# A change to a kernel

A Trainium2 kernel in Tile for eight cores. Each change is traced through the code before it is run; then its result is given, and at the end why.

## The inputs

From the reference program:

~~~python
D_MODEL = 1024
BATCH = 1
SEQ = 1024
DEPTH = 1
CHUNK = 64
EPS = 1e-6
D_MIX = D_MODEL
CONV_K = 4
SSD_HEADS = 8
SSD_HEAD_DIM = 64
SSD_DIM = SSD_HEADS * SSD_HEAD_DIM
SSD_GROUPS = 2
SSD_STATE = 128
SSD_CONV_DIM = SSD_DIM + 2 * SSD_GROUPS * SSD_STATE
ATT_HEADS = 4
ATT_KV_HEADS = 2
ATT_HEAD_DIM = 64
ATT_DIM = ATT_HEADS * ATT_HEAD_DIM
ATT_KV_DIM = ATT_KV_HEADS * ATT_HEAD_DIM
WINDOW = 128
WIN_CHUNKS = WINDOW // CHUNK
GDN_HEADS = 4
GDN_HEAD_K = 64
GDN_HEAD_V = 64
GDN_KDIM = GDN_HEADS * GDN_HEAD_K
GDN_DIM = GDN_HEADS * GDN_HEAD_V
GDN_CONV_DIM = 2 * GDN_KDIM + GDN_DIM
FF = ((8 * D_MODEL // 3 + 255) // 256) * 256
IN_SIZES = (ATT_DIM, ATT_KV_DIM, ATT_KV_DIM,
            SSD_DIM, SSD_CONV_DIM, SSD_HEADS,
            GDN_CONV_DIM, GDN_DIM, GDN_HEADS, GDN_HEADS)
IN_COLS = sum(IN_SIZES)
kernel_name = "hybrid_ssd_swa_gdn_sandwich_block"
_drawn_inputs = setup_float32
def setup_float32(seed: int = 0) -> dict:
    key = jax.random.key(0)
    ks = jax.random.split(key, 24)
    L = DEPTH
    def nrm(k, shape, scale):
        return jax.random.normal(k, shape, jnp.float32) * scale
    def gain(k, shape):
        return 1.0 + 0.05 * jax.random.normal(k, shape, jnp.float32)
    def dt_bias_init(k, shape):
        u = jax.random.uniform(k, shape, jnp.float32, math.log(1e-3), math.log(1e-1))
        dtv = jnp.exp(u)
        return dtv + jnp.log(-jnp.expm1(-dtv))
    def a_log_init(k, shape):
        return jnp.log(jax.random.uniform(k, shape, jnp.float32, 1.0, 16.0))
    return {
        "x": nrm(ks[0], (BATCH, SEQ, D_MODEL), 1.0),
        "pre_mix_norm": gain(ks[1], (L, D_MODEL)),
        "post_mix_norm": gain(ks[2], (L, D_MODEL)),
        "pre_ffn_norm": gain(ks[3], (L, D_MODEL)),
        "post_ffn_norm": gain(ks[4], (L, D_MODEL)),
        "w_in": nrm(ks[5], (L, D_MODEL, IN_COLS), D_MODEL ** -0.5),
        "w_out": nrm(ks[6], (L, D_MIX, D_MODEL), D_MIX ** -0.5),
        "attn_sinks": nrm(ks[7], (L, ATT_HEADS), 0.5),
        "ssd_conv_w": nrm(ks[8], (L, CONV_K, SSD_CONV_DIM), CONV_K ** -0.5),
        "ssd_conv_b": nrm(ks[9], (L, SSD_CONV_DIM), 0.01),
        "ssd_dt_bias": dt_bias_init(ks[10], (L, SSD_HEADS)),
        "ssd_A_log": a_log_init(ks[11], (L, SSD_HEADS)),
        "ssd_D": 1.0 + 0.1 * jax.random.normal(ks[12], (L, SSD_HEADS), jnp.float32),
        "ssd_norm_w": gain(ks[13], (L, SSD_DIM)),
        "gdn_conv_w": nrm(ks[14], (L, CONV_K, GDN_CONV_DIM), CONV_K ** -0.5),
        "gdn_dt_bias": dt_bias_init(ks[15], (L, GDN_HEADS)),
        "gdn_A_log": a_log_init(ks[16], (L, GDN_HEADS)),
        "gdn_norm_w": gain(ks[17], (L, GDN_HEAD_V)),
        "ffn_w_gate": nrm(ks[18], (L, D_MODEL, FF), D_MODEL ** -0.5),
        "ffn_w_up": nrm(ks[19], (L, D_MODEL, FF), D_MODEL ** -0.5),
        "ffn_w_down": nrm(ks[20], (L, FF, D_MODEL), FF ** -0.5),
    }
def setup_float32(seed=0):
    import zlib
    import numpy as np
    out = dict(_drawn_inputs(seed))
    spreads = {}
    factors = {'attn_sinks': 64.0,
     'ssd_conv_b': 5.464,
     'gdn_dt_bias': 34.68,
     'gdn_norm_w': 3.663,
     'gdn_A_log': 8.0}
    for name, (base, spread) in spreads.items():
        noise = np.random.default_rng([zlib.crc32(name.encode()), seed]).standard_normal(out[name].shape)
        drawn = base * np.exp(spread * noise) if base else spread * noise
        out[name] = __import__('jax').numpy.asarray(drawn.astype(out[name].dtype))
    for name, factor in factors.items():
        out[name] = (out[name] * factor).astype(out[name].dtype)
    return out
def setup_inputs():
    return {k: jnp.asarray(v).astype(jnp.bfloat16) for k, v in setup_float32(0).items()}
~~~

## The kernel

This version passes the check below. Parts that the changes do not touch are left out, as marked.

~~~python
import numpy as np
import ml_dtypes
import concourse.bass as bass
import concourse.tile as tile
from concourse import mybir
BF = mybir.dt.bfloat16
F32 = mybir.dt.float32
ACT = mybir.ActivationFunctionType
ALU = mybir.AluOpType
AX = mybir.AxisListType
EPS = 1e-6
NEG = -30000.0
GROUPS = [list(range(8))]
NK = 8
# ... lines 15 to 18 left out
def _tables():
# ... lines 20 to 43 left out
    pct = np.zeros((8, 128, 80), np.float32)
# ... lines 45 to 51 left out
def kernel(tc: tile.TileContext, ins: dict, outs: list) -> None:
# ... lines 53 to 58 left out
    pct_d = nc.inline_tensor(pct_np, name="pct")
    V, S, G, PE = nc.vector, nc.scalar, nc.gpsimd, nc.tensor
    from contextlib import ExitStack
    with ExitStack() as es:
# ... lines 63 to 65 left out
        PSB = {"ps": 4, "gz": 4}
        def ps(shape, dt=F32, tag="ps"):
            cnt[0] += 1
            return PSP.tile(shape, dt, tag=tag, name=f"ps{cnt[0]}", bufs=PSB[tag])
        def T(shape, dt=BF, name=None, tag=None, bufs=1):
            cnt[0] += 1
            return P.tile(shape, dt, name=f"{name or 't'}_{cnt[0]}", tag=tag or name or f"t{cnt[0]}", bufs=bufs)
# ... lines 73 to 75 left out
        win = ins["w_in"][0].rearrange("(k p) c -> p k c", p=128)
        wg1 = slot("wg1")
        g1 = wg1[:, 0:6144].rearrange("p (k c) -> p k c", k=8)
        g1z = wg1[:, 6144:8192].rearrange("p (k c) -> p k c", k=8)
        xo = T([128, 1024], name="xo")
        xp = T([128, 1024], name="xp")
        wba = T([128, NK, 16], name="wba")
        scl = T([128, 36], name="scl")
# ... lines 84 to 89 stand in the diff
        wz = T([128, 512], name="th", bufs=3)
        sp_pid = nc.sync.partition_id()
        nc.sync.dma_start(out=xo[:], in_=x[0, bass.ds(sp_pid * 128, 128), :])
        nc.sync.dma_start(out=xp[:], in_=x[0, bass.ds(((sp_pid + 7) % 8) * 128, 128), :])
# ... lines 94 to 99 stand in the diff
        S.preload_act_table_set("natural_log_exp_and_others")
        nc.sync.dma_start(out=pct[:], in_=pct_d[bass.ds(sp_pid, 1), :, :].rearrange("a p f -> (a p) f"))
        nc.sync.dma_start(out=wba[:, :, 0:8], in_=win[:, :, 3080:3088])
        nc.sync.dma_start(out=wba[:, :, 8:16], in_=win[:, :, 2048:2056])
# ... lines 104 to 110 stand in the diff
        ws1 = slot("ws1")
        s1 = ws1[:, 0:8192].rearrange("p (k c) -> p k c", k=8)
        nc.sync.dma_start(out=s1[:, :, 512:768], in_=win[:, :, 1536:1792])
        nc.sync.dma_start(out=cbr[0:1, :], in_=ins["ssd_conv_b"][:, :])
        nc.sync.dma_start(out=g1[:, :, 0:256], in_=win[:, :, 2056:2312])
        nc.sync.dma_start(out=s1[:, :, 0:512], in_=win[:, :, 1024:1536])
        nc.sync.dma_start(out=s1[:, :, 768:1024], in_=win[:, :, 1792:2048])
        nc.sync.dma_start(out=g1z, in_=win[:, :, 2824:3080])
        V.memset(prb[:], 0.0)
        nc.sync.dma_start(out=scl[:, 28:36], in_=ins["ssd_D"][0, :].partition_broadcast(128))
# ... lines 121 to 128 stand in the diff
        nc.sync.dma_start(out=prb[40:44, :], in_=ins["ssd_norm_w"][0, :].rearrange("(a b) -> a b", b=128))
        nc.sync.dma_start(out=prb[44:45, 0:64], in_=ins["gdn_norm_w"][:, :])
        nc.sync.dma_start(out=prb[44:45, 64:128], in_=ins["gdn_norm_w"][:, :])
        pmb = T([128, 1024], name="pmb")
        nc.sync.dma_start(out=pmb[:], in_=ins["post_mix_norm"][0, :].partition_broadcast(128))
        wo_ = slot("wout")
        wout = wo_[:, 0:8192].rearrange("p (k c) -> p k c", k=8)
        wod = ins["w_out"][0].rearrange("(k p) c -> p k c", p=128)
        for k in range(0, 8, 4):
            nc.sync.dma_start(out=wout[:, k:k + 4, :], in_=wod[:, k:k + 4, :])
        wgd = ins["ffn_w_gate"][0].rearrange("(k p) c -> p k c", p=128)
        wud = ins["ffn_w_up"][0].rearrange("(k p) c -> p k c", p=128)
        wdd = ins["ffn_w_down"][0].rearrange("(k p) c -> p k c", p=128)
# ... lines 142 to 158 left out
        ident = cst[:, 0:128]
# ... lines 160 to 167 left out
        V.memset(hsel[:], 0.0)
        V.memset(hsel[0:64, 0:1], 1.0)
        V.memset(hsel[64:128, 1:2], 1.0)
# ... lines 171 to 177 stand in the diff
            return S.activation(dst, tmp, ACT.Exp, scale=-0.5)
        def warm(pw, n):
            for _ in range(n):
                PE.matmul(pw[:], lhsT=wz[:, 0:128], rhs=wz[:], start=True, stop=True)
        ssq = T([128, 2], F32, name="ssq")
        rst = T([128, 2], F32, name="rst")
        lnv = T([128, 2], F32, name="lnv")
        hTo = T([128, NK, 256], name="hTo")
        dgb = T([128, 7168], name="dg")
        dg = dgb[:].rearrange("p (t c) -> p t c", c=128)
        dgg = dgb[:, 0:3072].rearrange("p (i b c) -> p i b c", i=4, c=128)
        dgs = dgb[:, 3072:7168].rearrange("p (i b c) -> p i b c", i=4, c=128)
        prmT = T([128, 64], F32, name="prmT")
        pw = ps([128, 512], tag="gz")
# ... lines 192 to 198 stand in the diff
        def diag_v(n):
            for _ in range(n):
                i, b = kd.pop(0)
                V.tensor_scalar(dgg[:, i, b, :], identh, pwg[:, i, b:b + 1], None, op0=ALU.mult)
        def diag_p(d, w_, b):
            G.tensor_tensor(d[:, :, b, :], idb, w_[:, :, b:b + 1].to_broadcast([128, 4, 128]), op=ALU.mult)
        kd = [(i, b) for b in (2, 3) for i in range(4)]
# ... lines 206 to 221 stand in the diff
            for k in range(4):
                kk = hf * 4 + k
                PE.matmul(pt[:, k, :], lhsT=xx[:, kk * 128:(kk + 1) * 128], rhs=dr[i][:], start=True, stop=True)
# ... lines 225 to 252 stand in the diff
        neg = T([128, 12], F32, name="neg")
# ... lines 254 to 276 stand in the diff
        da = T([128, 12], F32, name="da")
        V.scalar_tensor_tensor(da[:], sp[:], -1.0, an[:], op0=ALU.mult, op1=ALU.mult)
# ... lines 279 to 282 left out
        def decay_rr(lo):
            r2 = T([128, 2, 4, 128], name="rr", bufs=2)
            for z, eng in ((1, G), (0, V)):
                eng.tensor_tensor(r2[:, z], mle.unsqueeze(1).to_broadcast([128, 4, 128]),
                                  dah[:, z, lo:lo + 4].unsqueeze(2).to_broadcast([128, 4, 128]), op=ALU.mult)
            rrt[lo] = r2
        def decay_pe(lo):
            pe = ps([128, 4, 128])
            PE.matmul(pe[:], lhsT=ident, rhs=negm.unsqueeze(1).to_broadcast([128, 4, 128]), start=True, stop=False)
            for z in range(2):
# ... lines 293 to 299 stand in the diff
        def gconv_e(lo):
            S.copy(gT[:, lo:lo + 2, :], pg[lo][:])
        def gconv_a(lo):
            pc[lo] = ps([128, 2, 128])
            for t in (lo, lo + 1):
                blk = gcol[t] // 128
                for i in range(4):
                    PE.matmul(pc[lo][:, t - lo, :], lhsT=dgg[:, i, blk, :], rhs=gT[:, t, i:i + 128], start=(i == 0), stop=(i == 3))
        def gconv_t(lo):
            th[lo] = T([128, 2, 128], F32, name="th", bufs=3)
            S.activation(th[lo][:], pc[lo][:], ACT.Tanh)
        def gconv_m(lo, dst):
            V.scalar_tensor_tensor(dst, th[lo][:], 1.0, pc[lo][:], op0=ALU.add, op1=ALU.mult)
# ... lines 313 to 332 stand in the diff
        gconv_m(0, gq[:, 0:2, :])
        sq = T([128, 4, 128], name="sq")
        V.tensor_tensor(sq[:, 0:2], gq[:, 0:2], gq[:, 0:2], op=ALU.mult)
        pkk = [ps([128, 2, 128]) for _ in range(2)]
        for hh in range(4):
            o_, t = (hh % 2) * 64, hh // 2
            PE.matmul(pkk[hh % 2][:, t, :], lhsT=gq[o_:o_ + 64, t, :], rhs=gq[o_:o_ + 64, t, :], start=True, stop=True)
        pn = ps([128, 4], tag="gz")
# ... lines 341 to 343 left out
        AN = T([128, 4, 128], name="AN")
        ANr = T([128, 4, 128], F32, name="f2k", bufs=3)
# ... lines 346 to 353 stand in the diff
        V.reciprocal(r2k[:], ns[:, 0:4])
        dneg = T([128, 4], F32, name="dneg")
        V.scalar_tensor_tensor(dneg[:], r2k[:], -1.0, beta[:], op0=ALU.mult, op1=ALU.mult)
        for hh in (0, 2):
            V.tensor_scalar(AN[:, hh, :], ANr[:, hh, :], dneg[:, hh:hh + 1], None, op0=ALU.mult)
        for hh in (1, 3):
            S.activation(AN[:, hh, :], ANr[:, hh, :], ACT.Copy, scale=dneg[:, hh:hh + 1])
        rn = T([128, 8], F32, name="rn")
        mhalf = T([128, 4], F32, name="mhalf")
# ... lines 363 to 369 stand in the diff
        for t_ in TP:
            V.tensor_copy(t_[:, 0:512].rearrange("p (h c) -> p h c", h=4), ident.unsqueeze(1).to_broadcast([128, 4, 128]))
        def bc4(a):
            return a.unsqueeze(2).to_broadcast([128, 4, 64])
        def bc8(a):
            return a.unsqueeze(2).to_broadcast([128, 8, 64])
        sT = T([128, 8, 131], name="sT")
        sxb = T([128, 8, 128], name="sxb")
        sx, sB, sC = sxb[:, 0:4], sxb[:, 4:6], sxb[:, 6:8]
        Es = T([128, 8, 128], name="Es")
# ... lines 380 to 392 left out
        def ps_a(lo, j):
            if j == 0:
                pp[lo] = ps([128, 2, 131])
            t = lo + j
            for k in range(NK):
                PE.matmul(pp[lo][:, j, :], lhsT=s1[:, k, t * 128:t * 128 + 128], rhs=hTo[:, k, 125:256], start=(k == 0), stop=(k == NK - 1))
        def ps_e(lo, eng):
            (S.copy if eng is S else V.tensor_copy)(sT[:, lo:lo + 2, :], pp[lo][:])
        def ps_c(lo):
            sc[lo] = ps([128, 2, 128])
            for j in range(2):
                t = lo + j
                PE.matmul(sc[lo][:, j, :], lhsT=cbr[0:1, t * 128:t * 128 + 128], rhs=hrow[0:1, :], start=True, stop=False)
                for i in range(4):
                    PE.matmul(sc[lo][:, j, :], lhsT=dgs[:, i, t, :], rhs=sT[:, t, i:i + 128], start=False, stop=(i == 3))
        def ps_t(lo):
            th[lo] = T([128, 2, 128], F32, name="th", bufs=3)
            S.activation(th[lo][:], sc[lo][:], ACT.Tanh)
        def ps_m(lo):
            V.scalar_tensor_tensor(sxb[:, lo:lo + 2, :], th[lo][:], 1.0, sc[lo][:], op0=ALU.add, op1=ALU.mult)
        hold = {}
        def st_kv_T():
# ... lines 415 to 418 left out
        def st_kv_e():
            S.copy(kqv[:, 0:8], hold["pkq"][:].rearrange("p t (h d) -> p (t h) d", h=2))
        def st_kv_s():
# ... lines 422 to 425 left out
        def st_kv_g():
# ... lines 427 to 434 left out
            hold["pq"] = ps([128, 2, 128], BF)
# ... lines 436 to 439 left out
        def st_E(lo):
            pE[lo] = decay_pe(lo)
        def st_Ee(lo):
            S.activation(Es[:, lo:lo + 4, :], pE[lo][:], ACT.Exp)
        def st_T(lo):
            if lo == 4:
                hold["ptb"] = ps([128, 2, 128], BF)
                for t in range(2):
                    PE.transpose(hold["ptb"][:, t, :], sB[:, t, :], ident)
            else:
                hold[lo] = ps([128, 2, 128], BF)
                for t in range(2):
                    PE.transpose(hold[lo][:, t, :], sx[:, lo + t, :], ident)
        def st_Te(lo):
            if lo == 4:
                S.copy(Bt[:], hold["ptb"][:])
            else:
                S.copy(xt_[:, lo * 2:lo * 2 + 4, :], hold[lo][:].rearrange("p t (h d) -> p (t h) d", h=2))
        def st_x(lo):
            h = slice(lo * 2, lo * 2 + 4)
            V.tensor_tensor(xdt[:, h, :], xt_[:, h, :], bc4(sp[:, h]), op=ALU.mult)
            V.tensor_tensor(xdec[:, h, :], xdt[:, h, :], bc4(ex[:, 1, h]), op=ALU.mult)
        def st_state():
# ... lines 463 to 465 left out
        def st_state_e():
# ... lines 467 to 469 left out
        def st_ssend():
# ... lines 471 to 474 left out
        szs = T([128, 512], name="szs")
        szg = T([128, 256], name="szg")
        mix = T([128, 1024], name="mix")
        mixT = T([128, NK, 128], name="mixT")
        def z_p(nm, w_, lo, n, ks):
            if ks[0] == 0:
                hold[nm] = ps([128, 512])
            for k in ks:
                PE.matmul(hold[nm][:, 0:n], lhsT=hTo[:, k, 128:256], rhs=w_[:, k, lo:lo + n], start=(k == 0), stop=(k == NK - 1))
        def z_t(nm, n):
            hold[nm + "t"] = T([128, 512], F32, name="f2k", bufs=3)
            S.activation(hold[nm + "t"][:, 0:n], hold[nm][:, 0:n], ACT.Tanh, scale=0.5)
        def z_m(nm, dst, n):
# ... lines 488 to 509 stand in the diff
                if stages:
                    for f in stages.pop(0):
                        f()
# ... lines 513 to 516 left out
        for k in range(7):
            b = 1 << k
            bank = []
            for hf in range(2):
                pz = ps([128, 3, 128], tag="gz")
# ... lines 522 to 554 left out
            fill()
        WU = T([128, 2, 4, 64], name="WU")
        gsend32 = T([128, 192], F32, name="gsend")
        gsend = gsend32[:].bitcast(BF)
        gsM = gsend[:, 0:128].rearrange("p (t d) -> p t d", t=2)
        gsN = gsend32[:, 64:192].rearrange("p (t d) -> p t d", t=2)
        pmn = ps([128, 2, 2, 64], tag="gz")
        for t in range(2):
            pwu = ps([128, 2, 128], tag="gz")
            for c in range(2):
# ... lines 565 to 571 stand in the diff
                PE.matmul(pmn[o_:o_ + 64, t, 0, :], lhsT=WU[:, 0, hh, :], rhs=kdt[:, hh, :], start=True, stop=True)
# ... lines 573 to 579 stand in the diff
            (recv,) = cc.sems
            inc = cc.remote_dma_broadcast_einops(grecv32[:], gsend32[:], remote_sem=recv, repeat="R p f -> S p R f")
            cc.wait_inc(recv, inc, acquire=[grecv32[:]])
# ... lines 583 to 635 stand in the diff
            for k in range(NK):
                PE.matmul(pv[:, t, :], lhsT=hTo[:, k, t * 128:(t + 1) * 128], rhs=a1[:, k, 384:512], start=(k == 0), stop=(k == NK - 1))
# ... lines 638 to 640 left out
        for g in range(2):
            p_ = ps([128, 2, 256])
            PE.matmul(p_[:].rearrange("p j k -> p (j k)"), lhsT=ident, rhs=attb[:, g * 512:g * 512 + 512], start=True, stop=False)
            for j in range(2):
                PE.matmul(p_[:, j, :], lhsT=qsb[g * 64:g * 64 + 64, j, :], rhs=ksb[g * 64:g * 64 + 64, :], start=False, stop=(j == 1))
# ... lines 646 to 648 left out
        es_ = T([128, 4], F32, name="es_")
        den = T([128, 4], F32, name="den")
        psb = T([128, 4, 256], name="xp")
        def at_mx(g):
            V.tensor_reduce(mx[:, 2 * g:2 * g + 2], pss[g][:], axis=AX.X, op=ALU.max)
        def at_nm():
            V.tensor_tensor(mx[:], mx[:], scl[:, 24:28], op=ALU.max)
            V.tensor_scalar(nmx[:], mx[:], -1.0, None, op0=ALU.mult)
            V.tensor_tensor(es_[:], scl[:, 24:28], mx[:], op=ALU.subtract)
        def at_exp(h):
            S.activation(psb[:, h, :], pss[h // 2][:, h % 2, :], ACT.Exp, bias=nmx[:, h:h + 1], accum_out=den[:, h:h + 1])
        pTT = T([128, 8, 128], name="junk")
        def at_T():
            hold["ptp"] = ps([128, 8, 128], BF)
            for h in range(4):
                for t in range(2):
                    PE.transpose(hold["ptp"][:, h * 2 + t, :], psb[:, h, t * 128:(t + 1) * 128], ident)
        def at_Te(e, sl):
            (S.copy if e is S else V.tensor_copy)(pTT[:, sl], hold["ptp"][:, sl])
# ... lines 668 to 673 left out
        def at_m():
            V.tensor_tensor(den[:], den[:], es_[:], op=ALU.add)
            V.reciprocal(den[:], den[:])
            V.tensor_tensor(mix[:, 0:256].rearrange("p (h d) -> p h d", h=4), hold["po"][:],
                            den[:].unsqueeze(2).to_broadcast([128, 4, 64]), op=ALU.mult)
        def at_mT():
            hold["pmt0"] = ps([128, 2, 128], BF)
            for k in range(2):
# ... lines 682 to 688 stand in the diff
        Wc = T([128, 8, 8], F32, name="Wc")
        tm = T([128, 8, 8], F32, name="tm")
        Rs = T([128, 8, 8], F32, name="Rs")
        G.memset(Rs[:, 7, :], 0.0)
        G.tensor_tensor(tm[:], tot, pct[:, 56:64].unsqueeze(2).to_broadcast([128, 8, 8]), op=ALU.mult)
        for c in range(6, -1, -1):
            G.tensor_tensor(Rs[:, c, :], Rs[:, c + 1, :], tm[:, c + 1, :], op=ALU.add)
        G.tensor_tensor(Rs[:], Rs[:], pct[:, 64:72].unsqueeze(2).to_broadcast([128, 8, 8]), op=ALU.add)
        def ss_w():
            S.activation(Wc[:], Rs[:], ACT.Exp)
        scs = {}
        def ss_s(c, eng):
            scs[c] = T([128, 512], name="scs", bufs=3)
            eng.tensor_tensor(scs[c][:].rearrange("p (h d) -> p h d", h=8), srecv[:, c, 0:512].rearrange("p (h d) -> p h d", h=8),
                              Wc[:, c, :].unsqueeze(2).to_broadcast([128, 8, 64]), op=ALU.mult)
        def ss_p(cs):
            if cs[0] == 0:
                hold["ppv"] = ps([128, 512], tag="gz")
            for c in cs:
                PE.matmul(hold["ppv"][:], lhsT=ident, rhs=scs[c][:], start=(c == 0), stop=(c == 6))
# ... lines 709 to 711 left out
        def ss_yd():
            hold["pyd"] = ps([128, 8, 64])
# ... lines 714 to 721 stand in the diff
            G.tensor_tensor(eas.rearrange("p (h d) -> p h d", h=8), szs[:].rearrange("p (h d) -> p h d", h=8), bc8(ex[:, 0, 0:8]), op=ALU.mult)
        def ss_gy():
            G.tensor_tensor(ysz, ysum[:], szs[:], op=ALU.mult)
        def ss_yo():
            hold["pyo"] = ps([128, 2, 256])
            for g in range(2):
                PE.matmul(hold["pyo"][:, g, :], lhsT=sC[:, g, :], rhs=Pv[:, g * 256:g * 256 + 256], start=True, stop=True)
        yo = T([128, 512], F32, name="f2k", bufs=3)
# ... lines 730 to 736 stand in the diff
            sl = slice(g * 256, g * 256 + 256)
            V.tensor_tensor(yo[:, sl], hold["pyo"][:, g, :], eas[:, sl], op=ALU.mult)
            V.tensor_tensor(g_[:, sl], yo[:, sl], ysz[:, sl], op=ALU.add)
        def ss_q(g):
            sl = slice(g * 256, g * 256 + 256)
            S.activation(jk[:, sl], g_[:, sl], ACT.Square, accum_out=gssS[:, g:g + 1])
# ... lines 743 to 747 left out
        def ss_mT():
            hold["pmt1"] = ps([128, 4, 128])
            for k in range(4):
                PE.matmul(hold["pmt1"][:, k, :], lhsT=g_[:, k * 128:k * 128 + 128], rhs=drs[k // 2][:], start=True, stop=True)
        def ss_mTe():
            V.tensor_tensor(mixT[:, 2:4, :], hold["pmt1"][:, 0:2, :], prbT[:, 40:42].unsqueeze(2).to_broadcast([128, 2, 128]), op=ALU.mult)
            for k in (2, 3):
# ... lines 755 to 774 stand in the diff
            for hh in range(4):
# ... lines 776 to 830 stand in the diff
        for par in range(2):
            o_ = par * 64
            for t in range(2):
# ... lines 834 to 856 stand in the diff
        pa = [ps([128, 512], tag="gz") for _ in range(2)]
        def oproj(ns_, ks, last=False):
            for n in ns_:
                for k in ks:
                    PE.matmul(pa[n][:], lhsT=mixT[:, k, :], rhs=wout[:, k, n * 512:n * 512 + 512], start=(k == 0), stop=(last and k == ks[-1]))
        oproj([0, 1], [0, 1])
        pmt2 = ps([128, 2, 128], BF)
# ... lines 864 to 872 stand in the diff
        load_gu(4)
        def norm_residual(pa, wb, resid, dst, nm):
            s2 = T([128, 3], F32, name=f"s2{nm}")
            j2 = T([128, 1024], BF, name="junk")
            t2 = T([128, 1024], F32, name="f4k")
            for n in range(2):
                sl = slice(n * 512, n * 512 + 512)
                S.activation(j2[:, sl], pa[n][:], ACT.Square, accum_out=s2[:, n:n + 1])
# ... lines 881 to 884 left out
            for n in range(2):
                sl = slice(n * 512, n * 512 + 512)
# ... lines 887 to 930 left out
        pf = [ps([128, 512], tag="gz") for _ in range(2)]
# ... lines 932 to 943 left out
~~~

## The check

Each version is built for the chip and then run in the instruction-level simulator with its race detector on. The run must end, and the outputs must be finite and agree with the reference within bounds. A version can fail by a data race, a semaphore race, a deadlock, NaN or inf, wrong values, a read of memory that it has not written, or a refusal by the build. The simulator fills memory that was never written with NaN and refuses most reads of bytes that still belong to an earlier tile. Tile gives a tile its slot at its first write; tiles of one tag take their slots in the order in which the code first writes them, while other ready work may be reordered; a deadlock over slots is found when the kernel is built.

## Change 1, to the kernel above

~~~diff
--- before.py
+++ after.py
@@ -84,6 +84,7 @@
         pct = T([128, 80], F32, name="pct")
         cst = T([128, NCST], name="cst")
         prm = T([128, 128], name="prm")
+        prs = T([128, 128], name="prs")
         prb = T([128, 128], name="prb")
         cbr = T([128, 1024], name="junk")
         epsb = T([128, 1], F32, name="epsb")
@@ -94,6 +95,7 @@
         nc.scalar.dma_start(out=cst[:, 0:256], in_=const_d[:, 0:256])
         V.memset(wz[:], 0.0)
         V.memset(prm[:], 0.0)
+        V.memset(prs[:], 0.0)
         V.memset(epsb[:], EPS)
         nc.scalar.dma_start(out=prm[0:24, :], in_=ins["gdn_conv_w"][0].rearrange("a (b c) -> (a b) c", c=128))
         nc.scalar.dma_start(out=prm[24:32, :], in_=ins["pre_mix_norm"][0, :].rearrange("(a b) -> a b", b=128))
@@ -104,7 +106,7 @@
         for (o, nm, n) in ((8, "gdn_dt_bias", 4), (20, "gdn_A_log", 4), (0, "ssd_dt_bias", 8), (12, "ssd_A_log", 8)):
             nc.gpsimd.dma_start(out=scl[:, o:o + n], in_=ins[nm][0, :].partition_broadcast(128))
         nc.sync.dma_start(out=g1[:, :, 256:512], in_=win[:, :, 2312:2568])
-        nc.sync.dma_start(out=prm[32:64, :], in_=ins["ssd_conv_w"][0].rearrange("a (b c) -> (a b) c", c=128))
+        nc.sync.dma_start(out=prs[0:32, :], in_=ins["ssd_conv_w"][0].rearrange("a (b c) -> (a b) c", c=128))
         nc.sync.dma_start(out=cst[:, 256:768], in_=const_d[:, 256:768])
         nc.sync.dma_start(out=g1[:, :, 512:768], in_=win[:, :, 2568:2824])
         nc.sync.dma_start(out=cst[:, 768:NCST], in_=const_d[:, 768:NCST])
@@ -121,8 +123,11 @@
         nc.sync.dma_start(out=scl[:, 24:28], in_=ins["attn_sinks"][0, :].partition_broadcast(128))
         wa1 = slot("wa1")
         a1 = wa1[:, 0:8192].rearrange("p (k c) -> p k c", k=8)
-        for c0 in (0, 512):
-            nc.sync.dma_start(out=a1[:, :, c0:c0 + 512], in_=win[:, :, c0:c0 + 512])
+        for j in range(2):
+            for g in range(2):
+                nc.sync.dma_start(out=a1[:, :, j * 128 + g * 64:j * 128 + g * 64 + 64], in_=win[:, :, (2 * g + j) * 64:(2 * g + j) * 64 + 64])
+        nc.sync.dma_start(out=a1[:, :, 256:512], in_=win[:, :, 256:512])
+        nc.sync.dma_start(out=a1[:, :, 512:1024], in_=win[:, :, 512:1024])
         attb = T([128, 1024], name="attb")
         nc.sync.dma_start(out=attb[:], in_=bias_d[bass.ds(sp_pid, 1), :, :].rearrange("a p f -> (a p) f"))
         nc.sync.dma_start(out=prb[32:40, :], in_=ins["pre_ffn_norm"][0, :].rearrange("(a b) -> a b", b=128))
@@ -171,7 +176,7 @@
         hrow = T([1, 128], name="hrow")
         V.memset(hrow[:], 0.5)
         Zall = T([128, 3584], name="Zall")[:].rearrange("p (k c) -> p k c", k=7)
-        G.memset(Zall, 0.0)
+        V.memset(Zall, 0.0)
         v_pid = nc.vector.partition_id()
         def rsqrt(dst, src, scale, tmp):
             S.activation(tmp, src, ACT.Ln, scale=scale, bias=epsb[:, 0:1])
@@ -192,7 +197,7 @@
         warm(pw, 4)
         pst0 = ps([128, 128], BF, tag="gz")
         PE.transpose(pst0[:], prm[:], ident)
-        V.tensor_copy(prmT[:], pst0[:, 0:64])
+        V.tensor_copy(prmT[:, 0:32], pst0[:, 0:32])
         pwg = prmT[:, 0:24].rearrange("p (i b) -> p i b", i=4)
         pws = prmT[:, 32:64].rearrange("p (i b) -> p i b", i=4)
         idb = identh.unsqueeze(1).to_broadcast([128, 4, 128])
@@ -206,16 +211,14 @@
         junk1 = T([128, 1024], name="x1")
         junk2 = T([128, 1024], name="mix")
         S.activation(junk1[:], xo[:], ACT.Square, accum_out=ssq[:, 1:2])
+        V.scalar_tensor_tensor(junk2[:], xp[:], 1.0, xp[:], op0=ALU.mult, op1=ALU.mult, accum_out=ssq[:, 0:1])
         rsqrt(rst[:, 1:2], ssq[:, 1:2], 1.0 / 1024, lnv[:, 1:2])
-        S.activation(junk2[:], xp[:], ACT.Square, accum_out=ssq[:, 0:1])
         rsqrt(rst[:, 0:1], ssq[:, 0:1], 1.0 / 1024, lnv[:, 0:1])
         dr = {1: T([128, 128], name="dr1"), 0: T([128, 128], name="dr0")}
         V.tensor_scalar(dr[1][:], ident, rst[:, 1:2], None, op0=ALU.mult)
-        diag_v(3)
+        V.tensor_scalar(dr[0][:], ident, rst[:, 0:1], pct[:, 72:73], op0=ALU.mult, op1=ALU.mult)
         for b in (4, 5, 0, 1):
             diag_p(dgg, pwg, b)
-        for b in (4, 5, 0, 1, 2, 3, 6, 7):
-            diag_p(dgs, pws, b)
         def xT(i, hf):
             pt = ps([128, 4, 128])
             xx = (xp, xo)[i]
@@ -225,28 +228,18 @@
             return pt
         def pmw(hf, n):
             return prmT[:, 24 + hf * 4:28 + hf * 4].unsqueeze(2).to_broadcast([128, 4, n])
-        warm(pw, 3)
+        warm(pw, 5)
         pth = [xT(1, 0), xT(1, 1)]
+        ptp_ = [xT(0, 0), xT(0, 1)]
         V.tensor_tensor(hTo[:, 0:4, 128:256], pth[0][:], pmw(0, 128), op=ALU.mult)
-        V.tensor_scalar(dr[0][:], ident, rst[:, 0:1], pct[:, 72:73], op0=ALU.mult, op1=ALU.mult)
         for k in range(4):
             S.activation(hTo[:, 4 + k, 128:256], pth[1][:, k, :], ACT.Copy, scale=prmT[:, 28 + k:29 + k])
-        warm(pw, 1)
-        ptp_ = [xT(0, 0), xT(0, 1)]
+        an = T([128, 12], F32, name="an")
+        S.activation(an[:], scl[:, 12:24], ACT.Exp)
         V.tensor_tensor(hTo[:, 0:4, 0:128], ptp_[0][:], pmw(0, 128), op=ALU.mult)
         pba = ps([128, 16])
         for k in range(NK):
             PE.matmul(pba[:], lhsT=hTo[:, k, 128:256], rhs=wba[:, k, :], start=(k == 0), stop=(k == NK - 1))
-        V.tensor_tensor(hTo[:, 4:8, 0:128], ptp_[1][:], pmw(1, 128), op=ALU.mult)
-        gcol = [256, 384, 0, 128, 512, 640]
-        pg = {}
-        def gproj(lo):
-            pg[lo] = ps([128, 2, 131], tag="gz")
-            for j in range(2):
-                c = gcol[lo + j]
-                for k in range(NK):
-                    PE.matmul(pg[lo][:, j, :], lhsT=g1[:, k, c:c + 128], rhs=hTo[:, k, 125:256], start=(k == 0), stop=(k == NK - 1))
-        gproj(0)
         pre = T([128, 12], F32, name="pre")
         V.tensor_tensor(pre[:, 0:8], pba[:, 8:16], scl[:, 0:8], op=ALU.add)
         V.tensor_tensor(pre[:, 8:12], pba[:, 4:8], scl[:, 8:12], op=ALU.add)
@@ -254,23 +247,35 @@
         V.scalar_tensor_tensor(neg[:], pre[:], -1.0, pre[:], op0=ALU.mult, op1=ALU.min)
         nb = T([128, 4], F32, name="nb")
         V.tensor_scalar(nb[:], pba[:, 0:4], -1.0, 80.0, op0=ALU.mult, op1=ALU.min)
+        V.tensor_tensor(hTo[:, 4:8, 0:128], ptp_[1][:], pmw(1, 128), op=ALU.mult)
+        diag_v(8)
+        gcol = [256, 384, 0, 128, 512, 640]
+        pg = {}
+        def gproj(lo, js=(0, 1), tag="gz"):
+            if 0 in js:
+                pg[lo] = ps([128, 2, 131], tag=tag)
+            for j in js:
+                c = gcol[lo + j]
+                for k in range(NK):
+                    PE.matmul(pg[lo][:, j, :], lhsT=g1[:, k, c:c + 128], rhs=hTo[:, k, 125:256], start=(k == 0), stop=(k == NK - 1))
+        gproj(0)
         u = T([128, 12], F32, name="u")
-        an = T([128, 12], F32, name="an")
-        S.activation(an[:], scl[:, 12:24], ACT.Exp)
+        eb = T([128, 4], F32, name="eb")
         S.activation(u[:], neg[:], ACT.Exp)
-        eb = T([128, 4], F32, name="eb")
+        S.activation(eb[:], nb[:], ACT.Exp)
+        S.preload_act_table_set("natural_log")
         w1 = T([128, 12], F32, name="w1")
         V.tensor_scalar(w1[:], u[:], 1.0, None, op0=ALU.add)
         ln = T([128, 12], F32, name="ln")
-        S.preload_act_table_set("natural_log")
         S.activation(ln[:], w1[:], ACT.Ln)
-        S.activation(eb[:], nb[:], ACT.Exp)
         S.preload_act_table_set("exp_and_others")
         cor = T([128, 12], F32, name="cor")
         V.scalar_tensor_tensor(cor[:], w1[:], -1.0, u[:], op0=ALU.add, op1=ALU.subtract)
         rw1 = T([128, 12], F32, name="rw1")
         V.reciprocal(rw1[:], w1[:])
         V.tensor_tensor(cor[:], cor[:], rw1[:], op=ALU.mult)
+        gT = T([128, 6, 131], name="gT")
+        V.tensor_copy(gT[:, 0:2, :], pg[0][:])
         V.tensor_tensor(ln[:], ln[:], cor[:], op=ALU.subtract)
         sp = T([128, 12], F32, name="sp")
         V.scalar_tensor_tensor(sp[:], pre[:], 0.0, ln[:], op0=ALU.max, op1=ALU.add)
@@ -293,7 +298,6 @@
                 PE.matmul(pe[:], lhsT=mgt, rhs=rrt[lo][:, z], start=False, stop=(z == 1))
             return pe
         decay_rr(8)
-        gT = T([128, 6, 131], name="gT")
         gq = T([128, 4, 128], name="gq")
         gv = T([128, 2, 128], name="gv")
         pc, th = {}, {}
@@ -313,20 +317,20 @@
         beta = T([128, 4], F32, name="beta")
         V.tensor_scalar(beta[:], eb[:], 1.0, None, op0=ALU.add)
         V.reciprocal(beta[:], beta[:])
-        diag_v(5)
+        gconv_a(0)
+        gconv_t(0)
         gproj(4)
-        gconv_e(0)
         Eg = T([128, 4, 128], name="Eg")
         ex = T([128, 3, 12], F32, name="ex")
         pcs = ps([128, 3, 12])
         for r, m_ in enumerate((mle, mgt, ones)):
             for z in range(2):
                 PE.matmul(pcs[:, r, :], lhsT=m_, rhs=dah[:, z], start=(z == 0), stop=(z == 1))
-        gconv_a(0)
-        gconv_t(0)
         pE8 = decay_pe(8)
         S.activation(Eg[:], pE8[:], ACT.Exp)
         S.activation(ex[:], pcs[:], ACT.Exp)
+        pst1 = ps([128, 128], BF, tag="gz")
+        PE.transpose(pst1[:], prs[:], ident)
         ssend32 = T([128, 264], F32, name="ssend")
         ssend = ssend32[:].bitcast(BF)
         ngeg = T([128, 4], F32, name="ngeg")
@@ -346,8 +350,8 @@
         for par in range(2):
             V.tensor_tensor(ANr[:, par::2, :], pkk[par][:], Eg[:, par::2, :], op=ALU.mult)
         gconv_e(4)
-        gproj(2)
         gconv_a(4)
+        V.tensor_copy(prmT[:, 32:64], pst1[:, 0:32])
         ns = T([128, 8], F32, name="ns")
         V.tensor_scalar(ns[:, 0:4], pn[:], EPS, None, op0=ALU.add)
         r2k = T([128, 4], F32, name="r2k")
@@ -363,7 +367,8 @@
         G.memset(mhalf[:], -0.5)
         pow0 = G.tensor_tensor(rn[:, 0:4], ns[:, 0:4], mhalf[:], op=ALU.pow)
         gconv_t(4)
-        decay_rr(0)
+        for b in (4, 5, 0, 1, 2, 3, 6, 7):
+            diag_p(dgs, pws, b)
         TP = [T([128, 640], name=f"TP{hf}") for hf in range(2)]
         Tm = [t_[:, 0:256] for t_ in TP]
         Pm = [t_[:, 256:512] for t_ in TP]
@@ -488,22 +493,22 @@
             V.scalar_tensor_tensor(dst[:], hold[nm + "t"][:, 0:n], 1.0, hold[nm][:, 0:n], op0=ALU.add, op1=ALU.mult)
         stages = [
             [lambda: gconv_m(4, gv[:]), lambda: ps_a(4, 0)],
-            [lambda: ps_a(4, 1), lambda: gconv_e(2), lambda: ps_e(4, V)],
-            [st_kv_T, st_kv_s, lambda: gconv_a(2), lambda: st_E(0)],
-            [st_kv_e, lambda: gconv_t(2), lambda: ps_c(4), lambda: decay_rr(4)],
-            [st_kv_g, lambda: ps_t(4), lambda: st_Ee(0), lambda: ps_a(0, 0), lambda: gconv_m(2, gq[:, 2:4, :])],
+            [lambda: ps_a(4, 1)],
+            [st_kv_T, st_kv_s, lambda: ps_e(4, V)],
+            [st_kv_e, lambda: ps_c(4)],
+            [st_kv_g, lambda: ps_t(4), lambda: ps_a(0, 0)],
             [lambda: ps_m(4), lambda: ps_a(0, 1)],
-            [lambda: ps_e(0, V), lambda: ps_a(2, 0), lambda: st_T(4)],
-            [lambda: ps_c(0), lambda: ps_a(2, 1), lambda: st_Te(4)],
-            [lambda: ps_t(0), lambda: ps_e(2, V), lambda: st_E(4)],
-            [lambda: ps_m(0), lambda: ps_c(2), lambda: st_Ee(4)],
-            [lambda: ps_t(2), lambda: st_T(0), lambda: ps_a(6, 0)],
-            [lambda: ps_m(2), lambda: st_Te(0), lambda: ps_a(6, 1)],
-            [lambda: st_x(0), lambda: st_T(2), lambda: ps_e(6, V)],
-            [lambda: st_Te(2), lambda: ps_c(6)],
-            [lambda: st_x(2), lambda: ps_t(6)],
-            [st_state],
-            [st_state_e, st_ssend, lambda: ps_m(6)],
+            [lambda: ps_e(0, V), lambda: st_T(4), lambda: ps_a(2, 0)],
+            [lambda: st_Te(4), lambda: ps_c(0), lambda: decay_rr(0)],
+            [lambda: ps_t(0), lambda: ps_a(2, 1)],
+            [lambda: ps_m(0), lambda: ps_e(2, V), lambda: gproj(2, (0,), "ps")],
+            [lambda: ps_c(2), lambda: st_T(0)],
+            [lambda: ps_t(2), lambda: st_Te(0), lambda: gproj(2, (1,))],
+            [lambda: ps_m(2), lambda: st_x(0), lambda: gconv_e(2)],
+            [lambda: st_T(2), lambda: st_Te(2), lambda: gconv_a(2)],
+            [lambda: gconv_t(2), lambda: gconv_m(2, gq[:, 2:4, :])],
+            [lambda: st_x(2), st_state, st_state_e],
+            [st_ssend],
         ]
         def fill(n=1):
             for _ in range(n):
@@ -565,7 +570,7 @@
                 PE.matmul(pwu[:, c, :], lhsT=Pm[t][:, c * 128:c * 128 + 128], rhs=rwv[:, 2 * t + c, :], start=True, stop=True)
             V.tensor_tensor(WU[:, :, 2 * t:2 * t + 2, :], pwu[:].rearrange("p c (a d) -> p a c d", a=2),
                             br[:, 2 * t:2 * t + 2].unsqueeze(1).unsqueeze(3).to_broadcast([128, 2, 2, 64]), op=ALU.mult)
-        fill(2)
+        fill(1)
         for t in range(2):
             for par in range(2):
                 hh, o_ = 2 * t + par, par * 64
@@ -573,7 +578,6 @@
                 PE.matmul(pmn[o_:o_ + 64, t, 1, :], lhsT=kdt[:, hh, :], rhs=WU[:, 1, hh, :], start=True, stop=True)
         V.tensor_tensor(gsM, pmn[:, :, 0, :], gI[:], op=ALU.add)
         S.copy(gsN, pmn[:, :, 1, :])
-        fill(99)
         grecv32 = T([128, 8, 192], F32, name="grecv")
         grecv = grecv32[:].rearrange("p c f -> p (c f)").bitcast(BF).rearrange("p (c f) -> p c f", c=8)
         with tc.collective(replica_groups=GROUPS, shared_outs=[grecv32[:]], sems=1, stream="g") as cc:
@@ -583,53 +587,44 @@
         gate = T([1, 8], F32, name="gate")
         nc.sync.dma_start(out=gate[:], in_=gsend32[0:1, 184:192])
         load_gu(0)
-        scr = T([128, 7168], name="dg")
-        def sb(lo, n, dt=BF):
-            a = scr[:, lo:lo + n]
+        fill(99)
+        scz = T([128, 3584], name="Zall")
+        def sz(lo, n, dt=BF):
+            a = scz[:, lo:lo + n]
             return a.bitcast(F32) if dt == F32 else a
-        z_p("zg", g1z, 0, 256, range(0, 8))
         V.tensor_tensor(sq[:, 2:4], gq[:, 2:4], gq[:, 2:4], op=ALU.mult)
+        pq = ps([128, 2, 128])
+        for j in range(2):
+            for k in range(NK):
+                PE.matmul(pq[:, j, :], lhsT=a1[:, k, j * 128:j * 128 + 128], rhs=hTo[:, k, 128:256], start=(k == 0), stop=(k == NK - 1))
+        qsb = T([128, 2, 128], name="qsb")
+        S.mul(qsb[:], pq[:], 0.125)
         st_q_T()
         st_q_e()
         G.tensor_tensor(qet[:], kqv[:, 8:12, :], bc4(ex[:, 0, 8:12]), op=ALU.mult)
-        pqk = [ps([128, 2, 128]) for _ in range(2)]
+        pqk = [ps([128, 2, 128], tag="gz") for _ in range(2)]
         for hh in range(4):
             o_, t = (hh % 2) * 64, hh // 2
             PE.matmul(pqk[hh % 2][:, t, :], lhsT=gq[o_:o_ + 64, t, :], rhs=gq[o_:o_ + 64, 2 + t, :], start=True, stop=True)
-        z_t("zg", 256)
         pn2 = ps([128, 4], tag="gz")
         for t in range(2):
             PE.matmul(pn2[:, t * 2:t * 2 + 2], lhsT=sq[:, 2 + t, :], rhs=hsel[:], start=True, stop=True)
-        pbc = ps([128, 2, 128], tag="gz")
-        for g in range(2):
-            PE.matmul(pbc[:, g, :], lhsT=sB[:, g, :], rhs=sC[:, g, :], start=True, stop=True)
-        pqw = ps([128, 4, 128], BF, tag="gz")
-        for t in range(2):
-            PE.transpose(pqw[:, 2 + t, :], WU[:, 0, 2 * t:2 * t + 2, :].rearrange("p h d -> p (h d)"), ident)
         V.tensor_scalar(ns[:, 4:8], pn2[:], EPS, None, op0=ALU.add)
         G.tensor_tensor(rn[:, 4:8], ns[:, 4:8], mhalf[:], op=ALU.pow)
-        QK = sb(6656, 512).rearrange("p (h c) -> p h c", h=4)
+        QK = sz(0, 512).rearrange("p (h c) -> p h c", h=4)
         for hh in range(4):
             V.scalar_tensor_tensor(QK[:, hh, :], pqk[hh % 2][:, hh // 2, :], rn[:, hh:hh + 1], Eg[:, hh, :], op0=ALU.mult, op1=ALU.mult)
-        z_m("zg", szg, 256)
-        pq = ps([128, 2, 128])
-        for hh in range(4):
-            j, g = hh % 2, hh // 2
-            for k in range(NK):
-                PE.matmul(pq[g * 64:g * 64 + 64, j, :], lhsT=a1[:, k, hh * 64:hh * 64 + 64], rhs=hTo[:, k, 128:256], start=(k == 0), stop=(k == NK - 1))
-        qsb = T([128, 2, 128], name="qsb")
-        S.mul(qsb[:], pq[:], 0.125)
         pk = ps([128, 256])
         for k in range(NK):
             PE.matmul(pk[:], lhsT=a1[:, k, 256:384], rhs=hTo[:, k, :], start=(k == 0), stop=(k == NK - 1))
         ksb = T([128, 256], name="ksb")
         S.copy(ksb[:], pk[:])
+        pqw = ps([128, 4, 128], BF, tag="gz")
+        for t in range(2):
+            PE.transpose(pqw[:, 2 + t, :], WU[:, 0, 2 * t:2 * t + 2, :].rearrange("p h d -> p (h d)"), ident)
         for t in range(2):
             PE.transpose(pqw[:, t, :], qet[:, 2 * t:2 * t + 2, :].rearrange("p h d -> p (h d)"), ident)
-        MT = sb(0, 1024).rearrange("p (h c) -> p h c", h=8)
-        for g in range(2):
-            V.tensor_tensor(MT[:, g * 4:g * 4 + 4, :], pbc[:, g, :].unsqueeze(1).to_broadcast([128, 4, 128]), Es[:, g * 4:g * 4 + 4, :], op=ALU.mult)
-        qw = sb(4096, 512).rearrange("p (h c) -> p h c", h=4)
+        qw = sz(512, 512).rearrange("p (h c) -> p h c", h=4)
         V.tensor_copy(qw, pqw[:])
         pv = ps([128, 2, 128])
         for t in range(2):
@@ -682,7 +677,7 @@
                 PE.transpose(hold["pmt0"][:, k, :], mix[:, k * 128:(k + 1) * 128], ident)
         def at_mTe():
             S.copy(mixT[:, 0:2, :], hold["pmt0"][:])
-        xD = sb(4608, 512).rearrange("p (h d) -> p h d", h=8)
+        xD = sz(1024, 512).rearrange("p (h d) -> p h d", h=8)
         G.tensor_tensor(xD, xt_[:], bc8(scl[:, 28:36]), op=ALU.mult)
         prbT = T([128, 48], F32, name="prbT")
         tot = srecv32[:, :, 256:264]
@@ -714,8 +709,6 @@
             for hh in range(8):
                 PE.matmul(hold["pyd"][:, hh, :], lhsT=MT[:, hh, :], rhs=xdt[:, hh, :], start=True, stop=True)
         ysum = T([128, 512], F32, name="f2k", bufs=3)
-        ysz = sb(1024, 1024, F32)
-        eas = sb(2048, 1024, F32)
         def ss_ys():
             V.tensor_tensor(ysum[:], hold["pyd"][:].rearrange("p a b -> p (a b)"), xD.rearrange("p a b -> p (a b)"), op=ALU.add)
         def ss_ga():
@@ -730,7 +723,6 @@
         gssS = T([128, 2], F32, name="gssS")
         grsS = T([128, 2], F32, name="grsS")
         lnS = T([128, 2], F32, name="lnS")
-        g_ = sb(6144, 512)
         jk = T([128, 512], name="rwv")
         drs = [T([128, 128], name=f"drs{g}") for g in range(2)]
         def ss_g(g):
@@ -755,20 +747,12 @@
                 S.activation(mixT[:, 2 + k, :], hold["pmt1"][:, k, :], ACT.Copy, scale=prbT[:, 40 + k:41 + k])
         RM = grecv[:, :, 0:128].rearrange("p c (t d) -> p c t d", t=2)
         RN = grecv32[:, :, 64:192].rearrange("p c (t d) -> p c t d", t=2)
-        Sall = sb(3072, 1024).rearrange("p (c d) -> p c d", c=8)
+        Sall = sz(1536, 1024).rearrange("p (c d) -> p c d", c=8)
         V.memset(Sall[:, 0, :], 0.0)
         rq8 = T([128, 4], F32, name="rq8")
         rq64 = T([128, 4], F32, name="rq64")
         V.tensor_scalar(rq8[:], rn[:, 4:8], 0.0625, None, op0=ALU.mult)
         V.scalar_tensor_tensor(rq64[:], rq8[:], 4.0 / 64, rq8[:], op0=ALU.mult, op1=ALU.mult)
-        ss_w()
-        at_mx(0)
-        at_mx(1)
-        at_nm()
-        for h in range(4):
-            at_exp(h)
-        S.activation(es_[:], es_[:], ACT.Exp)
-        ss_yd()
         V.tensor_copy(Sall[:, 1, :].rearrange("p (t d) -> p t d", t=2), RN[:, 0])
         def scan(c):
             pS = ps([128, 2, 64], tag="gz")
@@ -776,55 +760,83 @@
                 o_, t = (hh % 2) * 64, hh // 2
                 PE.matmul(pS[o_:o_ + 64, t, :], lhsT=RM[o_:o_ + 64, c, t, :], rhs=Sall[o_:o_ + 64, c, t * 64:t * 64 + 64], start=True, stop=True)
             V.tensor_tensor(Sall[:, c + 1, :].rearrange("p (t d) -> p t d", t=2), pS[:], RN[:, c], op=ALU.add)
+        ss_w()
         scan(1)
-        z_p("zs", a1, 512, 512, range(0, 2))
+        at_mx(0)
+        ps_a(6, 0)
+        scan(2)
+        at_mx(1)
+        at_nm()
+        ps_a(6, 1)
+        ps_e(6, S)
+        at_exp(0)
+        at_exp(1)
+        decay_rr(4)
+        scan(3)
         ss_s(0, V)
         ss_s(1, G)
-        scan(2)
-        z_p("zs", a1, 512, 512, range(2, 4))
+        z_p("zs", a1, 512, 512, range(0, 3))
+        at_exp(2)
+        at_exp(3)
+        S.activation(es_[:], es_[:], ACT.Exp)
+        scan(4)
         ss_s(2, V)
-        scan(3)
-        z_p("zs", a1, 512, 512, range(4, 6))
-        ss_ys()
-        ss_p([0])
-        scan(4)
-        z_p("zs", a1, 512, 512, range(6, 8))
+        ss_p([0, 1])
+        ps_c(6)
+        ps_t(6)
+        st_E(4)
+        scan(5)
+        ps_m(6)
+        ss_s(3, G)
+        z_p("zs", a1, 512, 512, range(3, 8))
+        st_Ee(4)
         z_t("zs", 512)
-        ss_p([1])
-        ss_s(3, G)
-        ss_s(4, V)
-        scan(5)
+        scan(6)
+        Sb = T([128, 2, 64], name="Sb")
+        V.tensor_copy(Sb[:], Sall[:, bass.ds(v_pid, 1), :].rearrange("p a (t d) -> p (a t) d", t=2))
+        scr = T([128, 7168], name="dg")
+        def sb(lo, n, dt=BF):
+            a = scr[:, lo:lo + n]
+            return a.bitcast(F32) if dt == F32 else a
+        MT = sb(0, 1024).rearrange("p (h c) -> p h c", h=8)
+        ysz = sb(1024, 1024, F32)
+        eas = sb(2048, 1024, F32)
+        g_ = sb(6144, 512)
         at_T()
         at_Te(S, slice(0, 4))
-        ss_p([2])
+        pbc = ps([128, 2, 128], tag="gz")
+        for g in range(2):
+            PE.matmul(pbc[:, g, :], lhsT=sB[:, g, :], rhs=sC[:, g, :], start=True, stop=True)
+        z_m("zs", szs, 512)
+        ss_ga()
+        at_Te(V, slice(4, 8))
+        ss_s(4, V)
         ss_s(5, G)
-        z_m("zs", szs, 512)
-        scan(6)
-        ss_gy()
-        ss_ga()
-        ss_p([3, 4])
-        Sb = T([128, 2, 64], name="Sb")
-        V.tensor_copy(Sb[:], Sall[:, bass.ds(v_pid, 1), :].rearrange("p a (t d) -> p (a t) d", t=2))
+        for g in range(2):
+            V.tensor_tensor(MT[:, g * 4:g * 4 + 4, :], pbc[:, g, :].unsqueeze(1).to_broadcast([128, 4, 128]), Es[:, g * 4:g * 4 + 4, :], op=ALU.mult)
         ss_s(6, V)
+        ss_p([2, 3, 4])
+        z_p("zg", g1z, 0, 256, range(0, 8))
+        z_t("zg", 256)
         S.preload_act_table_set("natural_log_exp_and_others")
-        at_Te(S, slice(4, 8))
         for i in range(1, 4):
             load_gu(i)
         vn = T([128, 4, 64], name="vn")
         gss = T([128, 4], F32, name="gss")
         grs = T([128, 4], F32, name="grs")
         lng = T([128, 4], F32, name="lng")
-        o2 = sb(5120, 512, F32).rearrange("p (t a e) -> p t a e", t=2, a=2)
-        og = sb(5632, 512, F32).rearrange("p (t a e) -> p t a e", t=2, a=2)
+        o2 = sz(2560, 512, F32).rearrange("p (t a e) -> p t a e", t=2, a=2)
+        og = sz(3072, 512, F32).rearrange("p (t a e) -> p t a e", t=2, a=2)
         pvn = [ps([128, 2, 64]) for _ in range(2)]
         for t in range(2):
             for par in range(2):
                 o_ = par * 64
                 PE.matmul(pvn[par][:, t, :], lhsT=qw[o_:o_ + 64, 2 + t, :], rhs=Sb[o_:o_ + 64, t, :], start=True, stop=True)
-        ss_p([5, 6])
+        z_m("zg", szg, 256)
         for par in range(2):
             V.tensor_tensor(vn[:].rearrange("p (t a) d -> p t a d", a=2)[:, :, par, :], pvn[par][:],
                             WU[:, 1].rearrange("p (t a) d -> p t a d", a=2)[:, :, par, :], op=ALU.add)
+        ss_p([5, 6])
         ss_pe()
         at_o()
         pog = [ps([128, 2, 64]) for _ in range(2)]
@@ -834,23 +846,26 @@
                 PE.matmul(pog[par][:, t, :], lhsT=qw[o_:o_ + 64, t, :], rhs=Sb[o_:o_ + 64, t, :], start=True, stop=False)
                 PE.matmul(pog[par][:, t, :], lhsT=QK[:, 2 * t + par, :], rhs=vn[:, 2 * t + par, :], start=False, stop=True)
         at_m()
-        pstb = ps([128, 128], BF, tag="gz")
-        PE.transpose(pstb[:], prb[:], ident)
-        at_mT()
         szg4 = szg[:].rearrange("p (t a e) -> p t a e", t=2, a=2)
         for par in range(2):
             S.activation(o2[:, :, par, :], pog[par][:], ACT.Square)
             V.tensor_tensor(og[:, :, par, :], pog[par][:], szg4[:, :, par, :], op=ALU.mult)
+        ss_yd()
+        pstb = ps([128, 128], BF, tag="gz")
+        PE.transpose(pstb[:], prb[:], ident)
+        at_mT()
         V.tensor_reduce(gss[:], o2.rearrange("p t a e -> p (t a) e"), axis=AX.X, op=ALU.add)
         V.tensor_tensor(gss[:], gss[:], rq64[:], op=ALU.mult)
         rsqrt(grs[:], gss[:], 1.0, lng[:])
         at_mTe()
+        ss_ys()
+        V.tensor_tensor(ysz, ysum[:], szs[:], op=ALU.mult)
         ss_yo()
+        V.tensor_tensor(grs[:], grs[:], rq8[:], op=ALU.mult)
+        V.tensor_tensor(mix[:, 768:1024].rearrange("p (h e) -> p h e", h=4), og.rearrange("p t a e -> p (t a) e"), bc4(grs[:]), op=ALU.mult)
         V.tensor_copy(prbT[:], pstb[:, 0:48])
         ss_g(0)
         ss_q(0)
-        V.tensor_tensor(grs[:], grs[:], rq8[:], op=ALU.mult)
-        V.tensor_tensor(mix[:, 768:1024].rearrange("p (h e) -> p h e", h=4), og.rearrange("p t a e -> p (t a) e"), bc4(grs[:]), op=ALU.mult)
         ss_g(1)
         ss_q(1)
         ss_r()
@@ -864,9 +879,9 @@
         for k in range(2):
             PE.transpose(pmt2[:, k, :], mix[:, (6 + k) * 128:(7 + k) * 128], ident)
         S.activation(mixT[:, 6:8, :], pmt2[:], ACT.Copy, scale=prbT[:, 44:45])
+        oproj([0, 1], [6, 7])
         ss_d()
         ss_mT()
-        oproj([0, 1], [6, 7])
         ss_mTe()
         oproj([0], [2, 3, 4, 5], True)
         oproj([1], [2, 3, 4, 5], True)
~~~

### Trace

1. The hunks in order.
 - New tile `prs` with its memset; the `ssd_conv_w` DMA goes to `prs[0:32]` instead of `prm[32:64]`.
 - The `a1` query columns are loaded in permuted order.
 - The `Zall` memset moves to V.
 - `prmT[:, 0:32]` comes from `pst0`; `prmT[:, 32:64]` later from a new `pst1` (gz).
 - The `xp` sum of squares moves to V.
 - `dr[0]`, `diag_v`, `diag_p(dgs…)`, `gproj`, `an`, `eb` and `gT` are reordered.
 - The `stages` list is rewritten. `decay_rr(4)`, `st_E(4)`, `st_Ee(4)` and the lo=6 chain move after the collectives.
 - Scratch `scz` (tag Zall) is new; `scr` (tag dg) is taken later.
 - The tail is reordered: scans, z projections, `MT`, `ss_yd`.

2. `prs` and `prmT`. Does every reader follow its writer? `PE.transpose(pst0[:], prm[:], ident)` now needs only rows 0 to 31, which the `gdn_conv_w` (24) and `pre_mix_norm` (8) DMAs fill. `V.tensor_copy(prmT[:, 32:64], pst1[:, 0:32])` precedes `diag_p(dgs, pws, b)` in the code, so `pws` reads written bytes. The memset covers rows 32 to 127 of `prs`. Closed by that copy.

3. `a1` permutation. Column j\*128+g\*64 takes head 2g+j. The old query code put hh = 2g+j at partitions g\*64 and slot j. The new matmul with `lhsT=a1[:, k, j * 128:j * 128 + 128]` writes the same places: j=0 gives heads 0 and 2, j=1 gives heads 1 and 3. Columns 256:512 (k, v) and 512:1024 (z) stay put. The layout agrees.

4. `dg` slot. Is `scr` written while `dgb` is still needed? `scr`'s first write is in `ss_ga` or `MT`. The last uses of `dgb` are `gconv_a(2)` in the stages and `ps_c(6)`, both earlier in the code, so the release does not depend on a later instruction. `eas`, `ysz`, `MT` and `g_` are closure names bound before `ss_ga`, `ss_yd` and `ss_g` run. `ss_gy` is merely uncalled; its multiply stands inline after `ss_ys()`.

5. `scz` shares the tag Zall, 3584 elements. Its ranges are 0-512 QK, 512-1024 qw, 1024-1536 xD, 1536-2560 Sall, 2560-3072 o2, 3072-3584 og. They are disjoint and end exactly at 3584. The doubling loop's `Zall` uses come before, as far as printed lines show.

6. PSUM slots, four per tag. At the start pw, pst0, pg[0], pg[4], pst1 and pn take gz in turn; pw frees after `warm(pw, 5)` and pst0 after its copy. In the stages, `gproj(2, (0,), "ps")` holds pg[2] from stage 10 until `gconv_e(2)` in stage 13. Alongside are sc[2] and hold[0], three in all. In the tail, pss (2) plus pp[6] makes three. After `at_exp(1)` frees pss[0], zs enters; later zs, sc[6] and pE[4] make three. No cycle is visible.

7. Tag `th`, three slots. wz, gconv 0 and gconv 4 fill them; `ps_t(4)` takes wz's slot after the last warm. Key 2 of `th` is written by `ps_t(2)`, read by `ps_m(2)` one stage later, and only then rewritten by `gconv_t(2)`. No stale reference.

8. Tag `f2k`, three slots, first writes in the printed lines ANr, zs, zg, ysum, yo. ysum waits for ANr, long consumed; yo waits for zs, consumed by `z_m("zs", szs, 512)`. This closes.

9. Decay tiles `Es`. Who writes them? The only printed writer is `S.activation(Es[:, lo:lo + 4, :], pE[lo][:], ACT.Exp)` in `st_Ee(lo)`. The old list called `st_E(0)`, `st_Ee(0)`, `st_E(4)` and `st_Ee(4)`. The new list, stage by stage: gconv_m(4)/ps_a; ps_a; st_kv_T, st_kv_s, ps_e(4); st_kv_e, ps_c(4); st_kv_g, ps_t(4), ps_a(0,0); ps_m(4), ps_a; ps_e(0), st_T(4), ps_a; st_Te(4), ps_c(0), `decay_rr(0)`; ps_t(0), ps_a; ps_m(0), ps_e(2), gproj; ps_c(2), st_T(0); ps_t(2), st_Te(0), gproj; ps_m(2), st_x(0), gconv_e(2); st_T(2), st_Te(2), gconv_a(2); gconv_t(2), gconv_m(2); st_x(2), st_state, st_state_e; st_ssend. Neither `st_E(0)` nor `st_Ee(0)` stands there.

10. Could the moved tail hold them? It has `decay_rr(4)`, `st_E(4)` and `st_Ee(4)` only; `decay_rr(0)` builds `rrt[0]` and no printed line consumes it. Left-out lines are common to both versions, and the old list already had its own pair for lo=0; a second call there is not shown.

11. The reader. `V.tensor_tensor(MT[:, g * 4:g * 4 + 4, :], pbc[:, g, :]…, Es[:, g * 4:g * 4 + 4, :], op=ALU.mult)` at g=0 reads `Es[:, 0:4, :]`, 512 bf16 per partition. At g=1 it reads `Es[:, 4:8, :]`, written by `st_Ee(4)`. `Es` has its own tag with one buffer and no memset, so the first half holds no written bytes. Tile cannot order the read after a write that does not exist. `MT` for heads 0 to 3 then feeds `ss_yd`, ysum and mix, so NaN would follow in the output if the read itself were let through.

12. Other operands. `V.scalar_tensor_tensor(junk2…, accum_out=ssq[:, 0:1])` reads two SBUF inputs and writes SBUF, within VectorE's reach. `pqk` in gz is read by V from PSUM as the only PSUM tensor input. GpSimd's `diag_p` operands and `ss_ga` are all in SBUF, as they must be, since the Trainium skill's PSUM page gives GpSimd no PSUM access.

13. Weighing. Buffers, slots and layouts in steps 2 to 8 and 12 hold. The missing lo=0 decay stage is certain on every schedule: half of `Es` is read without ever having been written. The forecast is a read of unwritten memory at the `MT` multiply with g=0; NaN in the output is the second name for the same fault.

Verdict before the run: it reads memory that it has not written, or goes out of bounds (chance of passing: 3 in 100).

### Result

The version read memory that it had not written, or went out of bounds.

~~~text
concourse.bass_interp.WorkerFailure: Worker process crashed during simulation: 1 (exit code 1), 2 (exit code 1), 3 (exit code 1), 4 (exit code 1), 5 (exit code 1), 6 (exit code 1), 7 (exit code 1), 8 (exit code 1)
Worker 1 raised RuntimeError: Attempt to read data for sbuf tensor Es_85_420 (id: 73) accessed memory that's uninitialized
(The other workers' errors are in this exception's `raised`, and on stderr.)
~~~

## Trying a fix

Steps 9 to 11 found this fault. The message's `Es_85_420` is the one-buffer tile `Es`, and the workers stop on its unwritten bytes: `Es[:, 0:4, :]`. The repair must supply `st_E(0)` and `st_Ee(0)` after the listed `decay_rr(0)`; late stages hold fewest `ps` banks.

~~~diff
--- before.py
+++ after.py
@@ -507,6 +507,6 @@
             [lambda: ps_m(2), lambda: st_x(0), lambda: gconv_e(2)],
             [lambda: st_T(2), lambda: st_Te(2), lambda: gconv_a(2)],
-            [lambda: gconv_t(2), lambda: gconv_m(2, gq[:, 2:4, :])],
-            [lambda: st_x(2), st_state, st_state_e],
+            [lambda: gconv_t(2), lambda: gconv_m(2, gq[:, 2:4, :]), lambda: st_E(0)],
+            [lambda: st_Ee(0), lambda: st_x(2), st_state, st_state_e],
             [st_ssend],
         ]
~~~

`st_Ee(0)` writes heads 0 to 3 and `st_Ee(4)` the rest, both before `MT` reads them. The new `ps` bank lives beside `pc[2]` and likely a state bank, under the four slots, and its reader follows one stage later. `rr` has two buffers for three tiles, whose uses now all precede reuse safely. The remaining risk is a fault in the reordered tail or the later send that the stopped run hid. Chance of passing: 83 in 100.

The patched version passed the check.

The run confirms that the read of `Es` now finds written bytes; the patched version was not run on a chip. The patch cures the fault, and puts the pair back into the stages. "late stages hold fewest `ps` banks" is false as a superlative: of the stages' own banks, stage 1 holds only `pp[4]`. The "state bank" was a guess at left-out lines.

## Why change 1 failed

The rule that decides is that every slice of a tile is written before it is read; it comes from the message and the stated check. Before the change the stages' own calls for lo=0 protected the first half of `Es`. By the code a chip would be harmed too (not run): `MT` for heads 0 to 3 would use whatever the SBUF held in place of the decay.

The trace in hindsight. The forecast was right. Step 9 decided it, by listing the new stages in turn and finding neither call for lo=0; step 11 carried it to the reader. One word of step 11 is wrong: by the printed lines `ysum` goes on through `ysz` and `g_` to `mixT`, not to `mix`; the forecast does not rest on it. Recounted: the six ranges of `scz` end at 3584; `gproj(2, (0,), "ps")` is in stage 10 and `gconv_e(2)` in stage 13; 512 elements per partition are unwritten. Step 10 rests partly on left-out lines, for a second lo=0 call there; the message, with the repair that passed, settles that no such write reached the read. The patched version, which keeps the rest, supports steps 2 to 8 under the simulator.

To carry over. When a list of deferred calls is rewritten and some calls move elsewhere, pair each old call with a new one, argument by argument, and check that every slice of a tile written in parts still has its writer before the full read.
